# Two-phase PSUM bank layout, pairwise z-gate projection with 512-wide weights, dt folded into the decay exponent, and a new interleave of the SSD fill work

A Trainium2 kernel in Tile, reviewed for correctness before it was run.

## The reference

~~~python
import math
import jax, jax.numpy as jnp
from jax import lax
import numpy as np
D_MODEL = 1024
BATCH = 1
SEQ = 512
DEPTH = 1
ATTN_HEADS = 8
ATTN_HEAD_DIM = 64
ATTN_QK = ATTN_HEADS * 2 * ATTN_HEAD_DIM
ATTN_V = ATTN_HEADS * 2 * ATTN_HEAD_DIM
Q_BLOCK = 128
REL_BUCKETS = 32
REL_MAX_DIST = 128
SSM_EXPAND = 2
SSM_INNER = SSM_EXPAND * D_MODEL
SSM_HEAD_DIM = 64
SSM_HEADS = SSM_INNER // SSM_HEAD_DIM
SSM_GROUPS = 8
SSM_HEADS_PER_GROUP = SSM_HEADS // SSM_GROUPS
SSM_STATE = 128
SSM_CONV = 4
SSM_CHUNK = 128
SSM_CONV_DIM = SSM_INNER + 2 * SSM_GROUPS * SSM_STATE
FFN_DIM = ((8 * D_MODEL // 3 + 127) // 128) * 128
FFN_CONV = 3
N_BRANCHES = 2
IN_PROJ_SIZES = (ATTN_QK, ATTN_QK, ATTN_V, SSM_INNER, SSM_CONV_DIM, 2 * SSM_HEADS, N_BRANCHES * D_MODEL)
IN_PROJ_DIM = 2 * ATTN_QK + ATTN_V + SSM_INNER + SSM_CONV_DIM + 2 * SSM_HEADS + N_BRANCHES * D_MODEL
RMS_EPS = 1e-6
kernel_name = "hybrid_diffattn_bissd_convglu"
def rms_norm(x, w):
    xf = x.astype(jnp.float32)
    y = xf * lax.rsqrt(jnp.mean(xf * xf, axis=-1, keepdims=True) + RMS_EPS)
    return (y * w.astype(jnp.float32)).astype(x.dtype)
def split_columns(t, sizes):
    idx = np.cumsum(np.array(sizes[:-1])).tolist()
    return jnp.split(t, idx, axis=-1)
def dwconv_centred(u, w, b):
    width = w.shape[0]
    out = lax.conv_general_dilated(
        u, w[:, None, :].astype(u.dtype), window_strides=(1,),
        padding=[(width // 2, width - 1 - width // 2)],
        dimension_numbers=('NWC', 'WIO', 'NWC'), feature_group_count=u.shape[-1])
    return out + b.astype(u.dtype)
def t5_bucket(rel):
    half = REL_BUCKETS // 2
    max_exact = half // 2
    bucket = jnp.where(rel > 0, half, 0)
    n = jnp.abs(rel)
    nf = jnp.maximum(n, 1).astype(jnp.float32)
    large = max_exact + (jnp.log(nf / max_exact) / math.log(REL_MAX_DIST / max_exact)
                         * (half - max_exact)).astype(jnp.int32)
    large = jnp.minimum(large, half - 1)
    return bucket + jnp.where(n < max_exact, n, large)
def diff_attention(q, k, v, q_norm_w, k_norm_w, rel_bias, lam, lambda_init, subln_w):
    b, s, _ = q.shape
    q = rms_norm(q.reshape(b, s, ATTN_HEADS, 2, ATTN_HEAD_DIM), q_norm_w) * (ATTN_HEAD_DIM ** -0.5)
    k = rms_norm(k.reshape(b, s, ATTN_HEADS, 2, ATTN_HEAD_DIM), k_norm_w)
    v = v.reshape(b, s, ATTN_HEADS, 2 * ATTN_HEAD_DIM)
    nblk = s // Q_BLOCK
    q_blocks = jnp.moveaxis(q.reshape(b, nblk, Q_BLOCK, ATTN_HEADS, 2, ATTN_HEAD_DIM), 1, 0)
    kpos = jnp.arange(s, dtype=jnp.int32)
    table = rel_bias.astype(jnp.float32)
    def block(args):
        qb, start = args
        logits = jnp.einsum('bqhmd,bkhmd->bmhqk', qb, k, preferred_element_type=jnp.float32)
        qpos = start + jnp.arange(Q_BLOCK, dtype=jnp.int32)
        bias = table[t5_bucket(kpos[None, :] - qpos[:, None])]
        logits = logits + jnp.transpose(bias, (2, 0, 1))[None, None]
        p = jax.nn.softmax(logits, axis=-1)
        a = p[:, 0] - lam * p[:, 1]
        return jnp.einsum('bhqk,bkhe->bqhe', a.astype(v.dtype), v)
    starts = jnp.arange(nblk, dtype=jnp.int32) * Q_BLOCK
    o = lax.map(block, (q_blocks, starts))
    o = jnp.moveaxis(o, 0, 1).reshape(b, s, ATTN_HEADS, 2 * ATTN_HEAD_DIM)
    o = rms_norm(o, subln_w) * (1.0 - lambda_init)
    return o.reshape(b, s, ATTN_V)
def ssd_scan(xs, dt, a, bm, cm):
    b, s = xs.shape[:2]
    nc = s // SSM_CHUNK
    da = dt * a
    xdt = xs * dt[..., None]
    def to_chunks(t):
        return jnp.moveaxis(t.reshape(b, nc, SSM_CHUNK, *t.shape[2:]), 1, 0)
    mask = jnp.tril(jnp.ones((SSM_CHUNK, SSM_CHUNK), dtype=bool))[None, :, :, None, None]
    def step(state, inp):
        xc, dac, bc, cc = inp
        acs = jnp.cumsum(dac, axis=1)
        seg = acs[:, :, None] - acs[:, None, :]
        decay = jnp.exp(jnp.where(mask, seg, -jnp.inf))
        cb = jnp.einsum('blgn,bsgn->bgls', cc, bc)
        y = jnp.einsum('bgls,blsgr,bsgrp->blgrp', cb, decay, xc)
        y = y + jnp.einsum('blgn,bgrpn,blgr->blgrp', cc, state, jnp.exp(acs))
        to_end = jnp.exp(acs[:, -1:] - acs)
        state = state * jnp.exp(acs[:, -1])[..., None, None] + jnp.einsum('blgn,blgr,blgrp->bgrpn', bc, to_end, xc)
        return state, y
    init = jnp.zeros((b, SSM_GROUPS, SSM_HEADS_PER_GROUP, SSM_HEAD_DIM, SSM_STATE), jnp.float32)
    _, y = lax.scan(step, init, (to_chunks(xdt), to_chunks(da), to_chunks(bm), to_chunks(cm)))
    return jnp.moveaxis(y, 0, 1).reshape(xs.shape)
def bi_ssd(z, xbc, dt_raw, conv_w, conv_b, dt_bias_f, a_log_f, dt_bias_b, a_log_b, d_skip, norm_w):
    b, s, _ = z.shape
    gr = (SSM_GROUPS, SSM_HEADS_PER_GROUP)
    xbc = jax.nn.silu(dwconv_centred(xbc, conv_w, conv_b))
    xs, bm, cm = split_columns(xbc, (SSM_INNER, SSM_GROUPS * SSM_STATE, SSM_GROUPS * SSM_STATE))
    xs = xs.reshape(b, s, *gr, SSM_HEAD_DIM).astype(jnp.float32)
    bm = bm.reshape(b, s, SSM_GROUPS, SSM_STATE).astype(jnp.float32)
    cm = cm.reshape(b, s, SSM_GROUPS, SSM_STATE).astype(jnp.float32)
    dt_raw = dt_raw.astype(jnp.float32)
    dt_f = jax.nn.softplus(dt_raw[..., :SSM_HEADS] + dt_bias_f.astype(jnp.float32)).reshape(b, s, *gr)
    dt_b = jax.nn.softplus(dt_raw[..., SSM_HEADS:] + dt_bias_b.astype(jnp.float32)).reshape(b, s, *gr)
    a_f = -jnp.exp(a_log_f.astype(jnp.float32)).reshape(gr)
    a_b = -jnp.exp(a_log_b.astype(jnp.float32)).reshape(gr)
    y_f = ssd_scan(xs, dt_f, a_f, bm, cm)
    y_b = jnp.flip(ssd_scan(jnp.flip(xs, 1), jnp.flip(dt_b, 1), a_b, jnp.flip(bm, 1), jnp.flip(cm, 1)), 1)
    y = y_f + y_b + d_skip.astype(jnp.float32).reshape(gr)[..., None] * xs
    y = y.reshape(b, s, SSM_INNER) * jax.nn.silu(z.astype(jnp.float32))
    y = rms_norm(y.reshape(b, s, SSM_GROUPS, SSM_INNER // SSM_GROUPS), norm_w.reshape(SSM_GROUPS, -1))
    return y.reshape(b, s, SSM_INNER).astype(z.dtype)
def conv_glu(h, w_up, conv_w, conv_b, w_down):
    u = dwconv_centred(h @ w_up, conv_w, conv_b)
    gate, val = jnp.split(u, 2, axis=-1)
    return (jax.nn.silu(gate) * val) @ w_down
def setup_inputs(seed: int = 0) -> dict:
    key = jax.random.key(seed)
    ks = jax.random.split(key, 32)
    f32 = jnp.float32
    L = DEPTH
    def nrm(k, shape, scale):
        return jax.random.normal(k, shape, f32) * scale
    def gain(k, shape):
        return 1.0 + 0.02 * jax.random.normal(k, shape, f32)
    def dt_bias(k):
        u = jax.random.uniform(k, (L, SSM_HEADS), f32)
        dt = jnp.exp(u * (math.log(0.1) - math.log(0.001)) + math.log(0.001))
        return dt + jnp.log(-jnp.expm1(-dt))
    def a_log(k):
        return jnp.log(jax.random.uniform(k, (L, SSM_HEADS), f32, 1.0, 16.0))
    return {
        "x": jax.random.normal(ks[0], (BATCH, SEQ, D_MODEL), f32),
        "norm1_w": gain(ks[1], (L, D_MODEL)),
        "w_in": nrm(ks[2], (L, D_MODEL, IN_PROJ_DIM), D_MODEL ** -0.5),
        "q_norm_w": gain(ks[3], (L, ATTN_HEAD_DIM)),
        "k_norm_w": gain(ks[4], (L, ATTN_HEAD_DIM)),
        "rel_bias": nrm(ks[5], (REL_BUCKETS, ATTN_HEADS), 0.5),
        "lambda_q1": nrm(ks[6], (L, ATTN_HEAD_DIM), 0.1),
        "lambda_k1": nrm(ks[7], (L, ATTN_HEAD_DIM), 0.1),
        "lambda_q2": nrm(ks[8], (L, ATTN_HEAD_DIM), 0.1),
        "lambda_k2": nrm(ks[9], (L, ATTN_HEAD_DIM), 0.1),
        "subln_w": gain(ks[10], (L, 2 * ATTN_HEAD_DIM)),
        "w_attn_out": nrm(ks[11], (L, ATTN_V, D_MODEL), ATTN_V ** -0.5),
        "ssm_conv_w": nrm(ks[12], (L, SSM_CONV, SSM_CONV_DIM), SSM_CONV ** -0.5),
        "ssm_conv_b": nrm(ks[13], (L, SSM_CONV_DIM), 0.01),
        "dt_bias_f": dt_bias(ks[14]),
        "a_log_f": a_log(ks[15]),
        "dt_bias_b": dt_bias(ks[16]),
        "a_log_b": a_log(ks[17]),
        "d_skip": gain(ks[18], (L, SSM_HEADS)),
        "ssm_norm_w": gain(ks[19], (L, SSM_INNER)),
        "w_ssm_out": nrm(ks[20], (L, SSM_INNER, D_MODEL), SSM_INNER ** -0.5),
        "w_out": nrm(ks[21], (L, D_MODEL, D_MODEL), D_MODEL ** -0.5),
        "norm2_w": gain(ks[22], (L, D_MODEL)),
        "w_ffn_up": nrm(ks[23], (L, D_MODEL, 2 * FFN_DIM), D_MODEL ** -0.5),
        "ffn_conv_w": nrm(ks[24], (L, FFN_CONV, 2 * FFN_DIM), FFN_CONV ** -0.5),
        "ffn_conv_b": nrm(ks[25], (L, 2 * FFN_DIM), 0.01),
        "w_ffn_down": nrm(ks[26], (L, FFN_DIM, D_MODEL), FFN_DIM ** -0.5),
    }
def reference(x, norm1_w, w_in, q_norm_w, k_norm_w, rel_bias, lambda_q1, lambda_k1, lambda_q2, lambda_k2,
              subln_w, w_attn_out, ssm_conv_w, ssm_conv_b, dt_bias_f, a_log_f, dt_bias_b, a_log_b, d_skip,
              ssm_norm_w, w_ssm_out, w_out, norm2_w, w_ffn_up, ffn_conv_w, ffn_conv_b, w_ffn_down):
    for layer in range(DEPTH):
        lambda_init = 0.8 - 0.6 * math.exp(-0.3 * layer)
        h = rms_norm(x, norm1_w[layer])
        proj = h @ w_in[layer]
        q, k, v, z, xbc, dt_raw, gate_logits = split_columns(proj, IN_PROJ_SIZES)
        lam = (jnp.exp(jnp.sum(lambda_q1[layer].astype(jnp.float32) * lambda_k1[layer].astype(jnp.float32)))
               - jnp.exp(jnp.sum(lambda_q2[layer].astype(jnp.float32) * lambda_k2[layer].astype(jnp.float32)))
               + lambda_init)
        attn = diff_attention(q, k, v, q_norm_w[layer], k_norm_w[layer], rel_bias, lam, lambda_init,
                              subln_w[layer]) @ w_attn_out[layer]
        ssd = bi_ssd(z, xbc, dt_raw, ssm_conv_w[layer], ssm_conv_b[layer], dt_bias_f[layer], a_log_f[layer],
                     dt_bias_b[layer], a_log_b[layer], d_skip[layer], ssm_norm_w[layer]) @ w_ssm_out[layer]
        gate_attn, gate_ssd = jnp.split(gate_logits, N_BRANCHES, axis=-1)
        mixed = jax.nn.sigmoid(gate_attn) * attn + jax.nn.sigmoid(gate_ssd) * ssd
        x = x + mixed @ w_out[layer]
        x = x + conv_glu(rms_norm(x, norm2_w[layer]), w_ffn_up[layer], ffn_conv_w[layer], ffn_conv_b[layer],
                         w_ffn_down[layer])
    return x
_drawn_inputs = setup_inputs
def setup_inputs(seed=0):
    import zlib
    import numpy as np
    out = dict(_drawn_inputs(seed))
    spreads = {}
    factors = {'q_norm_w': 6.171,
     'k_norm_w': 7.848,
     'lambda_q1': 5.342,
     'lambda_k2': 8.0,
     'subln_w': 6.313,
     'ssm_conv_b': 7.442,
     'd_skip': 8.0,
     'ssm_norm_w': 5.791,
     'norm2_w': 4.326,
     'ffn_conv_b': 8.0}
    for name, (base, spread) in spreads.items():
        noise = np.random.default_rng([zlib.crc32(name.encode()), seed]).standard_normal(out[name].shape)
        drawn = base * np.exp(spread * noise) if base else spread * noise
        out[name] = __import__('jax').numpy.asarray(drawn.astype(out[name].dtype))
    for name, factor in factors.items():
        out[name] = (out[name] * factor).astype(out[name].dtype)
    return out
~~~

## The kernel before

This version passed the check below.

Parts that the change does not touch are left out, as marked.

~~~python
from contextlib import ExitStack
import concourse.bass as bass
import concourse.tile as tile
from concourse import mybir
from concourse.masks import make_identity
from concourse._compat import with_exitstack
F32 = mybir.dt.float32
F32R = mybir.dt.float32r
I32 = mybir.dt.int32
AF = mybir.ActivationFunctionType
ALU = mybir.AluOpType
AX = mybir.AxisListType
ADD, SUB, MUL, MAX, MIN = ALU.add, ALU.subtract, ALU.mult, ALU.max, ALU.min
P = 128
T = 512
D = 1024
NT = T // P
KD = D // P
HEADS = 8
GROUPS = 8
GH = 4
FFN = 2816
NF = FFN // P
EPS = 1e-6
LAMBDA_INIT = 0.2
CW = 256
HW = 512
C_Q, C_K, C_V, C_Z, C_X, C_B, C_C, C_DT, C_GA, C_GS = (
    0, 1024, 2048, 3072, 5120, 7168, 8192, 9216, 9280, 10304)
O_CW = 0
O_CB = O_CW + 4 * 32
O_SN = O_CB + 32
O_FW = O_SN + 16
O_FB = O_FW + 3 * 2 * NF
O_QN = O_FB + 2 * NF
O_KN = O_QN + 1
O_SUB = O_KN + 1
N_PP = O_SUB + 1
@with_exitstack
def hybrid_block_kernel(ctx: ExitStack, tc, x, w_in, w_attn, w_ssm, w_out, w_up, w_down,
                        pp_d, nw_d, rows_d, hd_d, relb_d, onehot_d, out, dbg=None):
    nc = tc.nc
    PS = bass.MemoryType.PSUM
    def pool(name, side="left", **kw):
        return tc.tile_pool(name=name, bufs=1, side=side, **kw)
    cpool = ctx.enter_context(pool("consts"))
    wpool = ctx.enter_context(pool("weights"))
    yopool = ctx.enter_context(pool("yo"))
    dram = ctx.enter_context(tc.tile_pool(name="dram", bufs=1, space=bass.MemoryType.DRAM))
    psum = ctx.enter_context(tc.tile_pool(name="psum", bufs=1, space=PS))
    hstack = ExitStack()
    hpool = hstack.enter_context(pool("hbig"))
    V, A, G, PE, SY = nc.vector, nc.scalar, nc.gpsimd, nc.tensor, nc.sync
    uid = [0]
    def nm(s):
        uid[0] += 1
        return f"{s}_{uid[0]}"
    def f(ap):
        return ap.bitcast(F32)
    BANKS = {"mm": 3, "lg": 2, "ta": 1, "av": 1, "tq": 1}
    def bank(tag):
        return psum.tile([P, 512], F32, tag=tag, bufs=BANKS[tag], name=nm(tag))
    ident = cpool.tile([P, P], F32, name="ident")
    make_identity(nc, ident)
    pp = cpool.tile([P, N_PP], F32, name="pp")
    small = cpool
    def rstd_of(ssq, k, n):
        v = small.tile([P, k], F32, tag=f"rsv{k}", bufs=2, name=nm("rsv"))
        y = small.tile([P, k], F32, tag=f"rsy{k}", bufs=3, name=nm("rsy"))
        t = small.tile([P, k], F32, tag=f"rst{k}", bufs=2, name=nm("rst"))
        V.tensor_scalar(v, ssq, 1.0 / n, EPS, MUL, ADD)
        V.tensor_scalar(y.bitcast(I32), v.bitcast(I32), -0.5, float(0x5F3759DF), MUL, ADD)
        V.tensor_scalar(v, v, -0.5, None, MUL)
        if k == 1:
# ... lines 75 to 83 left out
    def wtile(tag, shape, dt, bufs):
        t = wpool.tile([P, 4 * CW], dt, tag=tag, bufs=bufs, name=nm(tag))
        n = shape[0] * shape[1]
        return t[:, :n].rearrange("p (k c) -> p k c", c=shape[1])
    def load_raw(srcs, k0, nk):
        raw = wtile("raw", (nk, sum(s.shape[-1] for s in srcs)), F32, 3)
        c0 = 0
        for s in srcs:
            n = s.shape[-1]
            SY.dma_start(raw[:, :, c0:c0 + n], s[:, k0:k0 + nk, :])
            c0 += n
        return raw
    class RowChunk:
        def __init__(self, srcs, nk=KD, cw=CW, share=()):
            hk = 4 * CW // cw
            self.hk, self.parts = hk, []
            for k0 in range(0, nk, hk):
                n = min(hk, nk - k0)
                raw = load_raw(srcs, k0, n)
                hi, lo = wtile("whi", (n, cw), F32R, 3), wtile("wlo", (n, cw), F32R, 3)
                A.copy(hi, raw)
                (G if k0 in share else V).tensor_tensor(lo, raw, f(hi), SUB)
                self.parts.append((hi, lo))
        def h(self, kt):
            return self.parts[kt // self.hk][0][:, kt % self.hk, :]
        def l(self, kt):
            return self.parts[kt // self.hk][1][:, kt % self.hk, :]
    class ColChunk:
        def __init__(self, srcs, nk=KD):
            raws = [(k0, min(4, nk - k0), load_raw(srcs, k0, min(4, nk - k0))) for k0 in range(0, nk, 4)]
            self.parts = []
            for j in range(2):
# ... lines 116 to 125 left out
    def wview(w):
        return w.rearrange("(kt p) c -> p kt c", p=P)
    w_in_v, w_attn_v, w_ssm_v, w_out_v, w_up_v, w_down_v = map(
        wview, (w_in, w_attn, w_ssm, w_out, w_up, w_down))
    def wcols(v, c0, n=CW):
        return v[:, :, c0:c0 + n]
    class Split:
# ... lines 133 to 136 left out
        def l(self, kt, t0=0, n=T):
            return self.lo[kt // self.per][:, kt % self.per, t0:t0 + n]
    def mm3(ps, lhi, llo, rhi, rlo, first, last):
        PE.matmul(ps, lhsT=lhi, rhs=rhi, start=first, stop=False)
        PE.matmul(ps, lhsT=lhi, rhs=rlo, start=False, stop=False)
        PE.matmul(ps, lhsT=llo, rhs=rhi, start=False, stop=last)
    def feat(w, j, act, nk=KD, k0=0):
        return last_of(feat_steps(w, j, act, nk, k0))
    def feat_steps(w, j, act, nk=KD, k0=0):
        ps = bank("mm")
        for kt in range(nk):
            mm3(ps, w.h(j, kt), w.l(j, kt), act.h(k0 + kt), act.l(k0 + kt), kt == 0, kt == nk - 1)
            yield 0.64
        return ps
    def feat2(w, j, act, nk=KD):
        ps = bank("mm")
        for t0, n in ((0, T - P), (T - P, P)):
            for kt in range(nk):
                mm3(ps[:, t0:t0 + n], w.h(j, kt), w.l(j, kt), act.h(kt, t0, n), act.l(kt, t0, n),
                    kt == 0, kt == nk - 1)
        return ps
    def token(w, act, tb, nk=KD):
        return last_of(token_steps(w, act, tb, nk))
    def token_steps(w, act, tb, nk=KD):
        ps = bank("mm")[:, :CW]
        for kt in range(nk):
            mm3(ps, act.h(kt, tb * P, P), act.l(kt, tb * P, P), w.h(kt), w.l(kt), kt == 0, kt == nk - 1)
            yield 0.32
        return ps
    def mk_h():
        return hpool.tile([P, 4, T], F32R, tag="h", bufs=4, name=nm("h"))
    def mk_yo():
        return yopool.tile([P, 2, T], F32R, tag="yo", bufs=8, name=nm("yo"))
    def mk_yb(tag="yb"):
        return yopool.tile([P, 2, T], F32, tag=tag, bufs={"yb": 4, "yo": 8}[tag], name=nm("yb"))
    def norm_transpose(xw, rstd, dst, tb, shared=False):
        for q in range(2):
            c = slice(q * 512, (q + 1) * 512)
            if shared and q:
                A.activation(xw[:, c], xw[:, c], AF.Copy, scale=rstd)
            else:
                V.tensor_scalar(xw[:, c], xw[:, c], rstd, None, MUL)
            ps = bank(("tq", "ta")[q])
            for i in range(4):
                PE.transpose(ps[:, i * P:(i + 1) * P], xw[:, (4 * q + i) * P:(4 * q + i + 1) * P], ident)
            per = dst.per
            for b in range(4 // per):
                kt = 4 * q + b * per
                src = ps[:, b * per * P:(b + 1) * per * P].rearrange("p (k t) -> p k t", t=P)
                hi = dst.hi[kt // per][:, kt % per:kt % per + per, tb * P:(tb + 1) * P]
                lo = dst.lo[kt // per][:, kt % per:kt % per + per, tb * P:(tb + 1) * P]
                A.copy(hi, src)
                V.tensor_tensor(lo, src, f(hi), SUB)
    HALVES = (slice(0, 512), slice(512, 1024))
    def run(gen):
        for _ in gen:
            pass
    def last_of(gen):
        while True:
            try:
                next(gen)
            except StopIteration as e:
                return e.value
    def weave(main, fill, ratio):
        owed = 0.0
        for _ in main:
            owed += ratio
            while owed >= 1.0:
                owed -= 1.0
                next(fill, None)
        run(fill)
    def chain(*gens):
        for g in gens:
            yield from g
    def wide(tag="yb"):
        return mk_yb(tag).rearrange("p a t -> p (a t)")
    warm = cpool.tile([P, 1], F32, name="warm")
    G.memset(warm, 0.0)
    A.activation(warm, warm, AF.Exp)
    hT = Split([mk_h(), mk_h()], [mk_h(), mk_h()], 4)
    xt = [wide() for _ in range(NT)]
    n1row = wide("yo")
    tabD = dram.tile([HEADS, 1024], F32, name="tabD")
    SY.dma_start(xt[0], x[0:P, :])
    SY.dma_start(n1row, nw_d[0:1, :].to_broadcast([P, D]))
    def norm1(tb):
        sq = wide("yo")
        ss = small.tile([P, 1], F32, tag="ss", bufs=2, name=nm("ss"))
        A.activation(sq, xt[tb], AF.Square, accum_out=ss)
        for c in HALVES:
            G.tensor_tensor(xt[tb][:, c], xt[tb][:, c], n1row[:, c], MUL)
        norm_transpose(xt[tb], rstd_of(ss, 1, D), hT, tb, shared=tb > 0)
    def col(i):
        return pp[:, i:i + 1]
    rows = cpool.tile([P, 4 * 64 + 32], F32, name="rows")
    nlam = cpool.tile([P, 1], F32, name="nlam")
    acsD = dram.tile([GROUPS, NT, 2, GH, P], F32, name="acsD")
    mixD = dram.tile([KD, P, T], F32, name="mixD")
    dtk = cpool.tile([P, NT, 64], F32, name="dtk")
    acs = cpool.tile([P, NT, 64], F32, name="acs")
    eacs = cpool.tile([P, NT, 64], F32, name="eacs")
    elast = cpool.tile([P, NT, 64], F32, name="elast")
    wst = cpool.tile([P, NT, 64], F32, name="wst")
    hd = cpool.tile([64, 2], F32, name="hd")
    na = cpool.tile([64, 1], F32, name="na")
    def table(sp):
        def big():
            return sp.tile([P, NT, CW], F32, tag="v", bufs=2, name=nm("tab")).rearrange("p t c -> p (t c)")
        oh, tb_sb = big()[:32], big()[:HEADS]
        SY.dma_start(oh, onehot_d)
        rb = sp.tile([32, HEADS], F32, name="rb")
# ... lines 248 to 253 left out
    def parameters(sp):
# ... lines 255 to 257 left out
        pr = sp.tile([P, 2, 64], F32, name="pr")
        lv = rows[:, 0:256].rearrange("p (a b d) -> p a b d", a=2, b=2)
        G.tensor_tensor(pr, lv[:, :, 0, :], lv[:, :, 1, :], MUL)
        ls = sp.tile([P, 2], F32, name="ls")
# ... lines 262 to 277 left out
    def dt_part(ap):
        wdt = ColChunk([wcols(w_in_v, C_DT, CW)])
        ps = yield from feat_steps(wdt, 0, hT)
        big = [ap.tile([P, NT, CW], F32, tag="qk", bufs=4, name=nm("dt")).rearrange("p t c -> p (t c)")
# ... lines 282 to 285 left out
        A.activation(u, xx, AF.Abs)
        A.activation(u, u, AF.Exp, scale=-1.0)
        V.tensor_scalar(t, u, 2.0, None, ADD)
        for c in range(NT):
# ... lines 290 to 296 left out
        G.tensor_tensor(p_, p_, t, MUL)
        G.tensor_scalar(xx, xx, 0.0, None, MAX)
        G.tensor_scalar(p_, p_, 2.0, None, MUL)
        G.tensor_tensor(p_, p_, xx, ADD)
# ... lines 301 to 308 left out
        for d in range(2):
            for g in range(GROUPS):
                r0 = d * 32 + g * GH
                SY.dma_start(acsD[g, :, d].rearrange("c h l -> h c l"),
                             acf[r0:r0 + GH].rearrange("h (c l) -> h c l", l=P))
        yield None
        for src, dst in ((dtf, dtk), (acf, acs)):
            ps = bank("tq")
            for c in range(NT):
                PE.transpose(ps[:, c * 64:(c + 1) * 64], src[:, c * P:(c + 1) * P], ident[:64, :64])
            V.tensor_copy(dst.rearrange("p c h -> p (c h)"), ps[:, :256])
        A.activation(eacs, acs, AF.Exp)
        sel = halves[5][:, :2 * P].rearrange("p (d l) -> p d l", d=2)
        G.memset(sel, 1.0)
        for d, row in ((0, P - 1), (1, 0)):
            G.affine_select(out=sel[:, d, :], in_=sel[:, d, :], pattern=[[0, P]], compare_op=ALU.is_equal,
                            fill=0.0, base=-row, channel_multiplier=1)
        yield None
        ps = bank("tq")
        psv = ps[:, :256].rearrange("p (c h) -> p c h", h=64)
        for d in range(2):
            for c in range(NT):
                PE.matmul(psv[:, c, d * 32:(d + 1) * 32], lhsT=sel[:, d, :], rhs=acs[:, c, d * 32:(d + 1) * 32],
                          start=True, stop=True)
        A.activation(elast, psv, AF.Exp)
        V.tensor_tensor(wst, psv, acs, SUB)
        A.activation(wst, wst, AF.Exp)
        V.tensor_tensor(wst, wst, dtk, MUL)
        V.tensor_scalar(acs, acs, -1.0, None, MUL)
    with pool("attn", side="right", reuse_waits="tile") as ap:
        pairs, v_done = {}, set()
        def project(hp, w=None):
            ssq = ap.tile([P, 2, 16], F32, tag="ssq", bufs=2, name=nm("ssq"))
            qk = []
            for i, c0 in enumerate((C_Q, C_K)):
                if i or w is None:
                    w = RowChunk([wcols(w_in_v, c0 + hp * CW)])
                qt = ap.tile([P, NT, CW], F32, tag="qk", bufs=4, name=nm("qk"))
                qk.append(qt)
                for tb in range(NT):
                    ps = yield from token_steps(w, hT, tb)
                    A.copy(qt[:, tb, :], ps)
                    sq = ap.tile([P, CW], F32, tag="sq", bufs=2, name=nm("sq"))
                    A.activation(sq, ps, AF.Square)
                    V.tensor_reduce(ssq[:, i, tb * 4:(tb + 1) * 4],
                                    sq.rearrange("p (m d) -> p m d", d=64), AX.X, ADD)
                    yield 0.0
                r = rstd_of(ssq[:, i, :], 16, 64)
                v3 = qt.rearrange("p t (m d) -> p (t m) d", d=64)
                V.tensor_tensor(v3, v3, r.unsqueeze(2).broadcast_to([P, 16, 64]), MUL)
            w = RowChunk([wcols(w_in_v, C_V + hp * CW)])
            vt = ap.tile([P, NT, CW], F32, tag="v", bufs=2, name=nm("v"))
            pairs[hp] = (qk, vt)
            for tb in range(NT):
                ps = yield from token_steps(w, hT, tb)
                A.copy(vt[:, tb, :], ps)
                yield 0.0
            v_done.add(hp)
        def head_prep(h, i, parts):
            qk, _ = pairs[h // 2]
            ps = bank("tq")
            hh = h % 2
            for tb in range(NT):
                PE.transpose(ps[:, tb * P:(tb + 1) * P], qk[i][:, tb, hh * P:(hh + 1) * P], ident)
            hi = ap.tile([P, T], F32R, tag="qkh", bufs=4, name=nm("qkh"))
            lo = ap.tile([P, T], F32R, tag="qkl", bufs=4, name=nm("qkl"))
            hv_, lv_ = (hi[:, ::-1], lo[:, ::-1]) if i == 0 else (hi, lo)
            w = col((O_QN, O_KN)[i])
            A.activation(hv_, ps, AF.Copy, scale=w)
            V.scalar_tensor_tensor(lv_, ps, w, f(hv_), MUL, SUB)
            parts.append((hi, lo))
        def head_start(h):
            bias = ap.tile([P, 896], F32, tag="bias", bufs=2, name=nm("bias"))
            SY.dma_start(bias, bass.AP(tensor=tabD.tensor, offset=tabD.offset + h * 1024, ap=[[1, P], [1, 896]]))
            osb = ap.tile([P, NT, P], F32, tag="osb", bufs=2, name=nm("osb"))
            oss = ap.tile([P, NT], F32, tag="oss", bufs=2, name=nm("oss"))
            return bias, [], osb, oss
        probs, attT = {}, {}
        def qk_softmax(h, qb, state):
            bias, ((qh, ql), (kh, kl)), _, _ = state
            mx, nmx, sm, rs = (ap.tile([P, 2], F32, tag=t, bufs=6, name=nm(t)) for t in ("mx", "nmx", "smx", "rs"))
# ... lines 390 to 396 left out
            for m in range(2):
                ps = lgs[m]
                lg = ap.tile([P, T], F32, tag="lg", bufs=10, name=nm("lg"))
# ... lines 400 to 409 left out
        def prob_transpose(h, qb):
# ... lines 411 to 413 left out
            attT[h, qb] = at = ap.tile([P, T], F32, tag="at", bufs=2, name=nm("at"))
            A.copy(at, ps)
        def times_v(h, qb, state):
# ... lines 417 to 423 left out
            sq = ap.tile([P, P], F32, tag="osq", bufs=2, name=nm("osq"))
# ... lines 425 to 439 left out
        def attend(fill):
            STAGES = {"av": 0.86, "tr": 0.43, "qk": 1.28, "end": 0.43, "prep": 0.43}
            NEVER, SLOT = 1.0e9, 1.5
# ... lines 443 to 467 left out
            def emit(stage):
# ... lines 469 to 476 left out
                elif stage == "tr":
                    prob_transpose(h, qb)
                elif stage == "av":
                    times_v(h, qb, states[h])
                else:
                    head_end(i, states[i])
                nxt[stage] += 1
            while nxt["end"] < HEADS:
# ... lines 485 to 488 left out
                if stage:
# ... lines 490 to 492 left out
                    continue
                step = next(fill, None)
                clock = min(ready.values()) if step is None else clock + step
            run(fill)
        def dt_mixed(fill, dt, lag):
            owed = lag
            for step in fill:
                yield step
                owed += step
                if owed < lag:
                    continue
                owed = 0.0
                for step in dt:
                    if step is None:
                        break
                    yield step
            run(dt)
        def gate_attn():
            for cb in range(4):
                w = ColChunk([wcols(w_in_v, C_GA + cb * CW)])
                gate_a[cb] = mk_yb()
                for j in range(2):
                    ps = yield from feat_steps(w, j, hT)
                    sigmoid_of(gate_a[cb][:, j, :], ps)
                    yield 0.0
        table(ap)
        norm1(0)
        first = project(0, RowChunk([wcols(w_in_v, C_Q)], share=(0, 4)))
        for tb in range(1, NT):
            SY.dma_start(xt[tb], x[tb * P:(tb + 1) * P, :])
        for tb in range(1, NT):
            norm1(tb)
        run(first)
        parameters(ap)
        with tc.manual_schedule(engines={mybir.EngineType.PE}):
            attend(chain(project(1), project(2), project(3), dt_mixed(gate_attn(), dt_part(ap), 26.0)))
    def attn_out():
        oT = Split(o_hi, o_lo, 2)
        for cb in range(4):
            w = ColChunk([wcols(w_attn_v, cb * CW)])
            for j in range(2):
                ps = feat(w, j, oT)
                g = gate_a[cb][:, j, :]
                V.tensor_tensor(g, ps, g, MUL)
                SY.dma_start(mixD[2 * cb + j], g)
                yield
    y_hi, y_lo = [], []
    S_acc, gate_s = [None] * 4, [None] * 4
    with pool("ssd", side="right", reuse_waits="tile") as ap:
        ctxs = {}
        def conv_silu(ps, ct, tag, bufs):
            a = ap.tile([P, T], F32, tag=tag, bufs=bufs, name=nm(tag))
            A.activation(a, ps, AF.Identity, bias=col(O_CB + ct), scale=col(O_CW + 2 * 32 + ct))
            V.scalar_tensor_tensor(a[:, 1:], ps[:, :T - 1], col(O_CW + 32 + ct), a[:, 1:], MUL, ADD)
            V.scalar_tensor_tensor(a[:, 2:], ps[:, :T - 2], col(O_CW + ct), a[:, 2:], MUL, ADD)
            V.scalar_tensor_tensor(a[:, :T - 1], ps[:, 1:], col(O_CW + 3 * 32 + ct), a[:, :T - 1], MUL, ADD)
            th = ap.tile([P, T], F32, tag="th", bufs=2, name=nm("th"))
            A.activation(th, a, AF.Tanh)
            V.scalar_tensor_tensor(a, th, 1.0, a, ADD, MUL)
            return a
        def ssd_prep(g):
            w = ColChunk([wcols(w_in_v, C_B + g * P, P), wcols(w_in_v, C_C + g * P, P)])
            BT = conv_silu(feat(w, 0, hT), 16 + g, "bc", 4)
            yield
            CT = conv_silu(feat(w, 1, hT), 24 + g, "bc", 4)
            yield
            btok = ap.tile([P, NT, P], F32, tag="btok", bufs=2, name=nm("btok"))
            ps = bank("tq")
            for c in range(NT):
                PE.transpose(ps[:, c * P:(c + 1) * P], BT[:, c * P:(c + 1) * P], ident)
            A.copy(btok.rearrange("p c n -> p (c n)"), ps)
            cb = ap.tile([P, NT, P], F32, tag="cb", bufs=2, name=nm("cb"))
            ps = bank("ta")
            for c in range(NT):
                PE.matmul(ps[:, c * P:(c + 1) * P], lhsT=BT[:, c * P:(c + 1) * P], rhs=CT[:, c * P:(c + 1) * P],
                          start=True, stop=True)
            A.copy(cb.rearrange("p c l -> p (c l)"), ps)
            w = ColChunk([wcols(w_in_v, C_X + g * CW)])
            xf = []
            for j in range(2):
                xf.append(conv_silu(feat(w, j, hT), 2 * g + j, "xf", 2))
                yield
            xtok = ap.tile([P, NT, CW], F32, tag="xtok", bufs=2, name=nm("xtok"))
            for c2 in range(2):
                ps = bank("tq")
                for ci in range(2):
                    for j in range(2):
                        c = 2 * c2 + ci
                        PE.transpose(ps[:, (2 * ci + j) * P:(2 * ci + j + 1) * P], xf[j][:, c * P:(c + 1) * P], ident)
                A.copy(xtok[:, 2 * c2:2 * c2 + 2, :].rearrange("p c n -> p (c n)"), ps)
            w = RowChunk([wcols(w_in_v, C_Z + g * CW)])
            sz = ap.tile([P, NT, CW], F32, tag="sz", bufs=2, name=nm("sz"))
            for tb in range(NT):
                ps = token(w, hT, tb)
                A.activation(sz[:, tb, :], ps, AF.Tanh, scale=0.5)
                V.scalar_tensor_tensor(sz[:, tb, :], sz[:, tb, :], 1.0, ps, ADD, MUL)
                if tb % 2:
                    yield
            ctxs[g] = (CT, btok, cb, xtok, sz)
        def ssd_group(g):
            CT, btok, cb, xtok, sz = ctxs[g]
            h0 = g * GH
            S = ap.tile([P, 6, CW], F32, tag="S", bufs=1, name=nm("S"))
            def hv(apx, c, d):
                return apx[:, c, d * 32 + h0:d * 32 + h0 + GH]
            def heads(apx):
                return apx.rearrange("p (h q) -> p h q", q=64)
            def contribution(c, dirs):
                xw = ap.tile([P, 2, CW], F32, tag="xw", bufs=2, name=nm("xw"))
                for i, d in enumerate(dirs):
                    G.tensor_tensor(heads(xw[:, i, :]), heads(xtok[:, c, :]),
                                    hv(wst, c, d).unsqueeze(2).broadcast_to([P, GH, 64]), MUL)
                ps = bank("av")
                n = len(dirs) * CW
                PE.matmul(ps[:, :n], lhsT=btok[:, c, :], rhs=xw.rearrange("p d q -> p (d q)")[:, :n],
                          start=True, stop=True)
                return ps
            def carry(dst, prev, c, d, ps):
                e = hv(elast, c, d)
                for h in range(GH):
                    s = slice(h * 64, (h + 1) * 64)
                    V.scalar_tensor_tensor(dst[:, s], prev[:, s], e[:, h:h + 1], ps[:, s], MUL, ADD)
# ... lines 615 to 624 left out
            e = hv(elast, 1, 1)
            for h in range(GH):
                s = slice(h * 64, (h + 1) * 64)
                V.scalar_tensor_tensor(S[:, 0, s], S[:, 2, s], e[:, h:h + 1], S[:, 0, s], MUL, ADD)
            yield
            yz = ap.tile([P, NT, CW], F32, tag="yz", bufs=2, name=nm("yz"))
            yss = ap.tile([P, NT], F32, tag="yss", bufs=2, name=nm("yss"))
            for c in range(NT):
                E = ap.tile([P, 2, GH, P], F32, tag="E", bufs=2, name=nm("E"))
                SY.dma_start(E.rearrange("p d h l -> p (d h l)"),
                             acsD[g, c].rearrange("(o d) h l -> o (d h l)", o=1).to_broadcast([P, 2 * GH * P]))
                for d, sgn in ((0, 1), (1, -1)):
                    G.affine_select(out=E[:, d], in_=E[:, d], pattern=[[0, GH], [sgn, P]], compare_op=ALU.is_ge,
                                    fill=-1.0e30, base=0, channel_multiplier=-sgn)
                    for h in range(GH):
                        s = d * 32 + h0 + h
                        A.activation(E[:, d, h, :], E[:, d, h, :], AF.Exp, bias=acs[:, c, s:s + 1])
                W = ap.tile([P, GH, P], F32, tag="W", bufs=2, name=nm("W"))
                for h in range(GH):
                    s = h0 + h
                    A.activation(E[:, 1, h, :], E[:, 1, h, :], AF.Copy, scale=dtk[:, c, 32 + s:33 + s])
                    V.scalar_tensor_tensor(W[:, h, :], E[:, 0, h, :], dtk[:, c, s:s + 1], E[:, 1, h, :], MUL, ADD)
                V.tensor_tensor(W, W, cb[:, c, :].unsqueeze(1).broadcast_to([P, GH, P]), MUL)
                y = yz[:, c, :]
                G.tensor_tensor(heads(y), heads(xtok[:, c, :]),
                                rows[:, 256 + h0:256 + h0 + GH].unsqueeze(2).broadcast_to([P, GH, 64]), MUL)
                py = bank("lg")[:, :CW]
                for h in range(GH):
                    s = slice(h * 64, (h + 1) * 64)
                    PE.matmul(py[:, s], lhsT=W[:, h, :], rhs=xtok[:, c, s], start=True, stop=True)
                pi = bank("lg")
                i0, dirs = ((0, (1,)), (1, (0, 1)), (3, (0, 1)), (5, (0,)))[c]
                n = len(dirs) * CW
                PE.matmul(pi[:, :n], lhsT=CT[:, c * P:(c + 1) * P],
                          rhs=S[:, i0:i0 + len(dirs), :].rearrange("p d q -> p (d q)"), start=True, stop=True)
                V.tensor_tensor(y, y, py, ADD)
                for i, d in enumerate(dirs):
                    e = hv(eacs, c, d)
                    for h in range(GH):
                        s = slice(h * 64, (h + 1) * 64)
                        V.scalar_tensor_tensor(y[:, s], pi[:, i * CW + h * 64:i * CW + (h + 1) * 64], e[:, h:h + 1],
                                               y[:, s], MUL, ADD)
                V.scalar_tensor_tensor(y, y, 0.5, sz[:, c, :], MUL, MUL)
                sq = ap.tile([P, CW], F32, tag="ysq", bufs=1, name=nm("ysq"))
                A.activation(sq, y, AF.Square, accum_out=yss[:, c:c + 1])
                yield
            r = rstd_of(yss, NT, CW)
            V.tensor_tensor(yz, yz, r.unsqueeze(2).broadcast_to([P, NT, CW]), MUL)
            hi, lo = mk_yo(), mk_yo()
            for j in range(2):
                ps = bank("tq")
                for c in range(NT):
                    PE.transpose(ps[:, c * P:(c + 1) * P], yz[:, c, j * P:(j + 1) * P], ident)
                w = col(O_SN + 2 * g + j)
                A.activation(hi[:, j, :], ps, AF.Copy, scale=w)
                V.scalar_tensor_tensor(lo[:, j, :], ps, w, f(hi[:, j, :]), MUL, SUB)
            y_hi.append(hi)
            y_lo.append(lo)
        def ssm_out(q, finish=None):
            act = Split(y_hi[2 * q:2 * q + 2], y_lo[2 * q:2 * q + 2], 2)
            for cb in range(4):
                w = ColChunk([w_ssm_v[:, 4 * q:4 * q + 4, cb * CW:(cb + 1) * CW]], 4)
                if q == 0:
                    S_acc[cb] = mk_yb()
                for j in range(2):
                    s = S_acc[cb][:, j, :]
                    ps = feat(w, j, act, 4)
                    if q == 0:
                        A.copy(s, ps)
                    elif finish:
                        finish(2 * cb + j, s, ps)
                    else:
                        V.tensor_tensor(s, ps, s, ADD)
                yield
        def gate_ssd():
            for cb in range(4):
                w = ColChunk([wcols(w_in_v, C_GS + cb * CW)])
                gate_s[cb] = mk_yb("yo")
                for j in range(2):
                    sigmoid_of(gate_s[cb][:, j, :], feat(w, j, hT))
                    yield
        first = ssd_prep(0)
        next(first)
        next(first)
        weave(attn_out(), first, 0.5)
        for g in range(GROUPS):
            fill = [ssd_prep(g + 1)] if g + 1 < GROUPS else [gate_ssd()]
            n = 6 if g + 1 < GROUPS else 8
            if g >= 2 and g % 2 == 0:
                fill.append(ssm_out(g // 2 - 1))
                n += 4
            weave(ssd_group(g), chain(*fill), n / 5)
        mixed = Split([mk_h(), mk_h()], [mk_h(), mk_h()], 4)
        def base(kt):
            m = ap.tile([P, T], F32, tag="th", bufs=2, name=nm("mixa"))
            SY.dma_start(m, mixD[kt])
            s, g = S_acc[kt // 2][:, kt % 2, :], gate_s[kt // 2][:, kt % 2, :]
            V.tensor_tensor(s, s, g, MUL)
            V.tensor_tensor(s, s, m, ADD)
        def finish(kt, s, ps):
            g = gate_s[kt // 2][:, kt % 2, :]
            V.tensor_tensor(g, ps, g, MUL)
            G.tensor_tensor(s, s, g, ADD)
            hi, lo = mixed.h(kt), mixed.l(kt)
            A.copy(hi, s)
            V.tensor_tensor(lo, s, f(hi), SUB)
        for kt in range(KD):
            base(kt)
        run(ssm_out(3, finish))
    x2 = [wide() for _ in range(NT)]
    with pool("norm2", side="right", reuse_waits="tile") as sp:
        wo = []
        for hf in range(2):
            for k0 in range(0, KD, 2):
                raw = load_raw([wcols(w_out_v, hf * HW, HW)], k0, 2)
                hi = sp.tile([P, 2, HW], F32R, name=nm("woh"))
                lo = sp.tile([P, 2, HW], F32R, name=nm("wol"))
                A.copy(hi, raw)
                V.tensor_tensor(lo, raw, f(hi), SUB)
                wo.append((hi, lo))
        n2row = sp.tile([P, D], F32, name="n2row")
        SY.dma_start(n2row, nw_d[1:2, :].to_broadcast([P, D]))
# ... lines 747 to 749 left out
        for tb in range(NT):
            ss2 = small.tile([P, 2], F32, tag="ss2", bufs=2, name=nm("ss2"))
            sq = sp.tile([P, D], F32, tag="sq", bufs=2, name=nm("sq"))
            for hf in range(2):
                ps = bank("mm")
                for kt in range(KD):
                    hi, lo = wo[4 * hf + kt // 2]
                    mm3(ps, mixed.h(kt, tb * P, P), mixed.l(kt, tb * P, P), hi[:, kt % 2, :], lo[:, kt % 2, :],
                        kt == 0, kt == KD - 1)
                c = HALVES[hf]
                V.tensor_tensor(x2[tb][:, c], ps, x2[tb][:, c], ADD)
                A.activation(sq[:, c], x2[tb][:, c], AF.Square, accum_out=ss2[:, hf:hf + 1])
            ss = small.tile([P, 1], F32, tag="ss", bufs=2, name=nm("ss"))
# ... lines 763 to 766 left out
    hstack.close()
    apool = ctx.enter_context(pool("act", reuse_waits="tile"))
    fpool = ctx.enter_context(pool("ffn", side="right", reuse_waits="tile"))
    def mk_act():
        return apool.tile([P, 2, T], F32R, tag="act", bufs=NF, name=nm("act"))
    act = Split([mk_act() for _ in range(NF // 2)], [mk_act() for _ in range(NF // 2)], 2)
    def conv3(ps, ct, tag):
        a = fpool.tile([P, T], F32, tag=tag, bufs=2, name=nm(tag))
        A.activation(a, ps, AF.Identity, bias=col(O_FB + ct), scale=col(O_FW + 2 * NF + ct))
        V.scalar_tensor_tensor(a[:, 1:], ps[:, :T - 1], col(O_FW + ct), a[:, 1:], MUL, ADD)
        V.scalar_tensor_tensor(a[:, :T - 1], ps[:, 1:], col(O_FW + 4 * NF + ct), a[:, :T - 1], MUL, ADD)
        return a
    for cb in range(NF // 2):
        wg = ColChunk([wcols(w_up_v, cb * CW)])
        gates = []
        for j in range(2):
            a = conv3((feat2 if cb == j == 0 else feat)(wg, j, h2), 2 * cb + j, "ga")
            th = fpool.tile([P, T], F32, tag="th", bufs=2, name=nm("th"))
            A.activation(th, a, AF.Tanh)
            V.scalar_tensor_tensor(a, th, 1.0, a, ADD, MUL)
            gates.append(a)
        wu = ColChunk([wcols(w_up_v, FFN + cb * CW)])
        for j in range(2):
            kt = 2 * cb + j
            a = conv3(feat(wu, j, h2), NF + kt, "va")
            V.tensor_tensor(a, a, gates[j], MUL)
            A.copy(act.h(kt), a)
            V.tensor_tensor(act.l(kt), a, f(act.h(kt)), SUB)
    banks = ("mm", "mm", "mm", "lg", "lg", "ta", "av", "tq")
    for hf in range(2):
        c0 = hf * HW
        pso = [bank(banks[4 * hf + tb]) for tb in range(NT)]
        for kt0 in range(0, NF, 2):
            wd = RowChunk([w_down_v[:, kt0:kt0 + 2, c0:c0 + HW]], 2, HW)
            for tb in range(NT):
                for kt in range(kt0, kt0 + 2):
                    mm3(pso[tb], act.h(kt, tb * P, P), act.l(kt, tb * P, P),
                        wd.h(kt - kt0), wd.l(kt - kt0), kt == 0, kt == NF - 1)
        for tb in range(NT):
            for c in (slice(c0, c0 + CW), slice(c0 + CW, c0 + HW)):
                V.tensor_tensor(x2[tb][:, c], pso[tb][:, c.start - c0:c.stop - c0], x2[tb][:, c], ADD)
                SY.dma_start(out[tb * P:(tb + 1) * P, c], x2[tb][:, c])
def _one_hot_buckets():
    import math
    import numpy as np
    half, exact, max_dist = 16, 8, 128
    rel = np.arange(-511, 513)
# ... lines 814 to 820 left out
def _pack(i):
    import numpy as np
    def cols(v):
        return np.asarray(v).reshape(-1, P).T
# ... lines 825 to 840 left out
def _build(arrays):
    import concourse.bacc as _bacc
    nc = _bacc.Bacc("TRN2", target_bir_lowering=False, num_devices=1)
    args = [nc.dram_tensor(n, a.shape, mybir.dt.from_np(a.dtype), kind="ExternalInput").ap()
            for n, a in arrays.items()]
    o = nc.dram_tensor("out_dram", (T, D), F32, kind="ExternalOutput").ap()
# ... lines 847 to 857 left out
~~~

## The change

The change splits the PSUM pool into an attention phase and a later phase, so that the later phase has four `mm` banks and no `ta` bank. The z gate is computed for two groups at once with 512-column matmuls that accumulate in four banks over four weight chunks, so each stationary load serves twice the columns. Storing `ln(dt) - acs` as the exponent's bias removes the per-head dt multiplies and the `W` tile, and the room freed holds a third `sz` buffer. The fill schedule is rebalanced: z-gate work goes beside `attn_out` and the odd groups, and two steps of the SSD gate go beside group 0.

~~~diff
--- before.py
+++ after.py
@@ -1,5 +1,6 @@
 from contextlib import ExitStack
+from itertools import islice
 import concourse.bass as bass
 import concourse.tile as tile
 from concourse import mybir
 from concourse.masks import make_identity
@@ -46,9 +47,8 @@
     cpool = ctx.enter_context(pool("consts"))
     wpool = ctx.enter_context(pool("weights"))
     yopool = ctx.enter_context(pool("yo"))
     dram = ctx.enter_context(tc.tile_pool(name="dram", bufs=1, space=bass.MemoryType.DRAM))
-    psum = ctx.enter_context(tc.tile_pool(name="psum", bufs=1, space=PS))
     hstack = ExitStack()
     hpool = hstack.enter_context(pool("hbig"))
     V, A, G, PE, SY = nc.vector, nc.scalar, nc.gpsimd, nc.tensor, nc.sync
     uid = [0]
@@ -56,11 +56,19 @@
         uid[0] += 1
         return f"{s}_{uid[0]}"
     def f(ap):
         return ap.bitcast(F32)
-    BANKS = {"mm": 3, "lg": 2, "ta": 1, "av": 1, "tq": 1}
+    phase = {}
+    def open_banks(name, **banks):
+        phase["stack"] = ExitStack()
+        phase["pool"] = phase["stack"].enter_context(
+            tc.tile_pool(name=name, bufs=1, space=PS, reuse_waits="tile"))
+        phase["banks"] = banks
     def bank(tag):
-        return psum.tile([P, 512], F32, tag=tag, bufs=BANKS[tag], name=nm(tag))
+        if tag not in phase["banks"]:
+            tag = "tq"
+        return phase["pool"].tile([P, 512], F32, tag=tag, bufs=phase["banks"][tag], name=nm(tag))
+    open_banks("psum1", mm=3, lg=2, ta=1, av=1, tq=1)
     ident = cpool.tile([P, P], F32, name="ident")
     make_identity(nc, ident)
     pp = cpool.tile([P, N_PP], F32, name="pp")
     small = cpool
@@ -175,9 +183,9 @@
             if shared and q:
                 A.activation(xw[:, c], xw[:, c], AF.Copy, scale=rstd)
             else:
                 V.tensor_scalar(xw[:, c], xw[:, c], rstd, None, MUL)
-            ps = bank(("tq", "ta")[q])
+            ps = bank(("tq", "av")[q])
             for i in range(4):
                 PE.transpose(ps[:, i * P:(i + 1) * P], xw[:, (4 * q + i) * P:(4 * q + i + 1) * P], ident)
             per = dst.per
             for b in range(4 // per):
@@ -333,9 +341,11 @@
         A.activation(elast, psv, AF.Exp)
         V.tensor_tensor(wst, psv, acs, SUB)
         A.activation(wst, wst, AF.Exp)
         V.tensor_tensor(wst, wst, dtk, MUL)
-        V.tensor_scalar(acs, acs, -1.0, None, MUL)
+        V.tensor_scalar(dtk, dtk, 1.0e-37, None, MAX)
+        A.activation(dtk, dtk, AF.Ln)
+        V.tensor_tensor(acs, dtk, acs, SUB)
     with pool("attn", side="right", reuse_waits="tile") as ap:
         pairs, v_done = {}, set()
         def project(hp, w=None):
             ssq = ap.tile([P, 2, 16], F32, tag="ssq", bufs=2, name=nm("ssq"))
@@ -525,8 +535,11 @@
         run(first)
         parameters(ap)
         with tc.manual_schedule(engines={mybir.EngineType.PE}):
             attend(chain(project(1), project(2), project(3), dt_mixed(gate_attn(), dt_part(ap), 26.0)))
+    phase["stack"].close()
+    open_banks("psum2", mm=4, lg=2, av=1, tq=1)
+    ctx.enter_context(phase["stack"])
     def attn_out():
         oT = Split(o_hi, o_lo, 2)
         for cb in range(4):
             w = ColChunk([wcols(w_attn_v, cb * CW)])
@@ -538,9 +551,9 @@
                 yield
     y_hi, y_lo = [], []
     S_acc, gate_s = [None] * 4, [None] * 4
     with pool("ssd", side="right", reuse_waits="tile") as ap:
-        ctxs = {}
+        ctxs, szs = {}, {}
         def conv_silu(ps, ct, tag, bufs):
             a = ap.tile([P, T], F32, tag=tag, bufs=bufs, name=nm(tag))
             A.activation(a, ps, AF.Identity, bias=col(O_CB + ct), scale=col(O_CW + 2 * 32 + ct))
             V.scalar_tensor_tensor(a[:, 1:], ps[:, :T - 1], col(O_CW + 32 + ct), a[:, 1:], MUL, ADD)
@@ -579,19 +592,27 @@
                     for j in range(2):
                         c = 2 * c2 + ci
                         PE.transpose(ps[:, (2 * ci + j) * P:(2 * ci + j + 1) * P], xf[j][:, c * P:(c + 1) * P], ident)
                 A.copy(xtok[:, 2 * c2:2 * c2 + 2, :].rearrange("p c n -> p (c n)"), ps)
-            w = RowChunk([wcols(w_in_v, C_Z + g * CW)])
-            sz = ap.tile([P, NT, CW], F32, tag="sz", bufs=2, name=nm("sz"))
-            for tb in range(NT):
-                ps = token(w, hT, tb)
-                A.activation(sz[:, tb, :], ps, AF.Tanh, scale=0.5)
-                V.scalar_tensor_tensor(sz[:, tb, :], sz[:, tb, :], 1.0, ps, ADD, MUL)
-                if tb % 2:
-                    yield
-            ctxs[g] = (CT, btok, cb, xtok, sz)
+            ctxs[g] = (CT, btok, cb, xtok)
+        def z_gate(g):
+            for i in range(2):
+                szs[g + i] = ap.tile([P, NT, CW], F32, tag="sz", bufs=3, name=nm("sz"))
+            pss = [bank("mm") for _ in range(NT)]
+            for k0 in range(0, KD, 2):
+                w = RowChunk([w_in_v[:, k0:k0 + 2, C_Z + g * CW:C_Z + (g + 2) * CW]], 2, HW)
+                for tb in range(NT):
+                    for kt in range(k0, k0 + 2):
+                        mm3(pss[tb], hT.h(kt, tb * P, P), hT.l(kt, tb * P, P), w.h(kt - k0), w.l(kt - k0),
+                            kt == 0, kt == KD - 1)
+                    if k0 == KD - 2:
+                        for i in range(2):
+                            sz, ps = szs[g + i][:, tb, :], pss[tb][:, i * CW:(i + 1) * CW]
+                            A.activation(sz, ps, AF.Tanh, scale=0.5)
+                            V.scalar_tensor_tensor(sz, sz, 1.0, ps, ADD, MUL)
+                yield
         def ssd_group(g):
-            CT, btok, cb, xtok, sz = ctxs[g]
+            (CT, btok, cb, xtok), sz = ctxs[g], szs[g]
             h0 = g * GH
             S = ap.tile([P, 6, CW], F32, tag="S", bufs=1, name=nm("S"))
             def hv(apx, c, d):
                 return apx[:, c, d * 32 + h0:d * 32 + h0 + GH]
@@ -638,13 +659,10 @@
                                     fill=-1.0e30, base=0, channel_multiplier=-sgn)
                     for h in range(GH):
                         s = d * 32 + h0 + h
                         A.activation(E[:, d, h, :], E[:, d, h, :], AF.Exp, bias=acs[:, c, s:s + 1])
-                W = ap.tile([P, GH, P], F32, tag="W", bufs=2, name=nm("W"))
-                for h in range(GH):
-                    s = h0 + h
-                    A.activation(E[:, 1, h, :], E[:, 1, h, :], AF.Copy, scale=dtk[:, c, 32 + s:33 + s])
-                    V.scalar_tensor_tensor(W[:, h, :], E[:, 0, h, :], dtk[:, c, s:s + 1], E[:, 1, h, :], MUL, ADD)
+                W = E[:, 0]
+                V.tensor_tensor(W, W, E[:, 1], ADD)
                 V.tensor_tensor(W, W, cb[:, c, :].unsqueeze(1).broadcast_to([P, GH, P]), MUL)
                 y = yz[:, c, :]
                 G.tensor_tensor(heads(y), heads(xtok[:, c, :]),
                                 rows[:, 256 + h0:256 + h0 + GH].unsqueeze(2).broadcast_to([P, GH, 64]), MUL)
@@ -702,19 +720,22 @@
                 gate_s[cb] = mk_yb("yo")
                 for j in range(2):
                     sigmoid_of(gate_s[cb][:, j, :], feat(w, j, hT))
                     yield
-        first = ssd_prep(0)
+        first = chain(ssd_prep(0), z_gate(0))
         next(first)
         next(first)
-        weave(attn_out(), first, 0.5)
+        weave(attn_out(), first, 0.75)
+        gates = gate_ssd()
         for g in range(GROUPS):
-            fill = [ssd_prep(g + 1)] if g + 1 < GROUPS else [gate_ssd()]
-            n = 6 if g + 1 < GROUPS else 8
-            if g >= 2 and g % 2 == 0:
+            fill = [ssd_prep(g + 1)] if g + 1 < GROUPS else [gates]
+            if g == 0:
+                fill.append(islice(gates, 2))
+            elif g % 2 == 0:
                 fill.append(ssm_out(g // 2 - 1))
-                n += 4
-            weave(ssd_group(g), chain(*fill), n / 5)
+            elif g + 1 < GROUPS:
+                fill.append(z_gate(g + 1))
+            weave(ssd_group(g), chain(*fill), 6 / 5 if g in (0, 7) else 8 / 5)
         mixed = Split([mk_h(), mk_h()], [mk_h(), mk_h()], 4)
         def base(kt):
             m = ap.tile([P, T], F32, tag="th", bufs=2, name=nm("mixa"))
             SY.dma_start(m, mixD[kt])
@@ -791,9 +812,9 @@
             a = conv3(feat(wu, j, h2), NF + kt, "va")
             V.tensor_tensor(a, a, gates[j], MUL)
             A.copy(act.h(kt), a)
             V.tensor_tensor(act.l(kt), a, f(act.h(kt)), SUB)
-    banks = ("mm", "mm", "mm", "lg", "lg", "ta", "av", "tq")
+    banks = ("mm", "mm", "mm", "mm", "lg", "lg", "av", "tq")
     for hf in range(2):
         c0 = hf * HW
         pso = [bank(banks[4 * hf + tb]) for tb in range(NT)]
         for kt0 in range(0, NF, 2):
~~~

## The check

The check is the build for the chip, then a run in the instruction-level simulator with its race detector on. The run must end, and the outputs must be finite and agree with the reference within bounds. The ways it can end:

A. it passes
B. a data race: two accesses to the same memory (SBUF, PSUM or DRAM) that nothing orders, a PSUM bank conflict among them
C. a semaphore race: a wait that different increments can meet, or an increment or clear that is not ordered with a wait and can change what the wait sees
D. deadlock or hang: instructions wait on each other for ever, whether the build finds the cycle, the simulator stops, or the run times out
E. NaN or inf turns up in an output or on the way
F. wrong values: finite, but they differ from the reference by more than the check allows
G. a read of memory that was never written or still holds another tile's data, or an access out of bounds
H. the build refuses the kernel: no space, an operand or instruction that the hardware rules do not allow, or a check of the builder such as low-precision accumulation
I. the chip stops the program with an error

## The review, before the run

**Least trusted: `z_gate(0)` woven into `attn_out`.** `z_gate` takes `pss = [bank("mm") for _ in range(NT)]`, which is all four `mm` slots of `open_banks("psum2", mm=4, ...)`. Its first step writes all four. They are released only after the Tanh and `scalar_tensor_tensor` reads at `k0 == KD - 2`, three yields later. Beside `ssd_group` this is harmless, because that generator uses only `av`, `lg` and `tq`. `attn_out`, however, calls `feat`, which takes `bank("mm")`.

Trips of `weave(attn_out(), first, 0.75)`:
- `attn_out` yields eight times. Two of `ssd_prep(0)`'s four yields are already spent.
- Fill steps fall after main yields 2, 3, 4, 6, 7 and 8.
- The third fill step ends `ssd_prep(0)` and runs z chunk 0, so the four banks are held from main yield 4.
- Code order is then: attn cb=2 (both j), z chunk 1, attn cb=3 j=0, z chunk 2, attn cb=3 j=1, z chunk 3.

The four remaining attn `feat` results cannot get an `mm` slot until z chunk 3 finishes. Tile may run ready z work ahead of them, so the weight slots decide.

`whi` and `wlo` have three slots each. A z `RowChunk` with `cw=HW` takes one of each. A `ColChunk` most likely takes one per j: its body is elided, but eight K tiles by 128 columns exactly fill a `wtile`. First-write order for `whi` is z0, a2j0, a2j1, z1, a3j0, a3j1, z2, z3.
- z0 is consumed and freed; a2j0 and a2j1 stay held, since their matmuls lack an `mm` bank.
- z1 takes the third slot, is consumed and freed.
- a3j0 takes that slot and is stuck too.
- a3j1 finds no slot. z2 has the same tag and must be first written after a3j1, so it never starts.
- `pss` needs z2 and z3, the held weights need `mm`, and `mm` needs `pss`. This is a closed cycle.

Reordering other ready work does not break it, because order within a tag is fixed. Separate `ColChunk` tags would avoid it, but at 4 KiB per tile the SBUF budget looks too tight for them.

**Checked and found safe**
- PSUM capacity: 3+2+1+1+1 and 4+2+1+1 are both eight banks, the per-partition count in the Trainium skill's PSUM page.
- Phase switch: `attend` drains its fill with `run(fill)` before `phase["stack"].close()`, so no generator keeps a phase-1 bank. `reuse_waits="tile"` orders the reuse.
- `ta` falls back to `tq` in `bank`. The `cb` matmuls and `btok` transposes then share one bank in sequence, each copied out before the next. The final `banks` tuple matches psum2.
- `sz` with three buffers: `z_gate(2)` runs beside group 1, when only `szs[1]` is live, and the pattern repeats at groups 3 and 5.
- `islice(gates, 2)` consumes exactly cb=0. Later `yo` use peaks at four gates plus four y tiles, which is eight.
- Odd-group weaves: `ssd_prep` finishes before `z_gate` starts, and the main generator takes neither `mm` nor weights.
- Accumulation: each z bank holds one group, starting at `kt == 0` and stopping at `kt == KD - 1`, with 512 columns.
- `dtk` is last used linearly in `wst` before it becomes a logarithm. `acs` is already used for `eacs` and the `sel` matmuls, and `acsD` is stored from `acf`.
- Numerics: `exp(acs[l] - acs[s] + ln dt[s])` equals the old product. The clamp at 1e-37 is a normal fp32 number, and masked entries at -1e30 still give 0. Rounding of the merged bias is about 1e-5 for sums of a few hundred.
- `W = E[:, 0]` is updated in place on one engine, after both exponentials.

Chances: A 14%, B 2%, C 1%, D 74%, E 1%, F 3%, G 1%, H 4%, I 0%.

Forecast: D.

## The result

The version deadlocked.

~~~text
DeadlockException: Deadlock detected!
Tile mm_841_4291 (needed by I-4292, InstMatmult from kernel.py::148) is waiting for a slot of tag 'mm' of pool 'psum2' (bufs=4); all of that tag's slots are held by mm_828_4241, mm_829_4242, mm_830_4243, mm_831_4244.
Tile raw_857_4475 (needed by I-4476, InstDMACopy from kernel.py::101) is waiting for a slot of tag 'raw' of pool 'weights' (bufs=3); all of that tag's slots are held by raw_846_4375, raw_847_4377, raw_853_4418.
Tile whi_850_4385 (needed by I-4387, InstTensorCopy from kernel.py::127) is waiting for a slot of tag 'whi' of pool 'weights' (bufs=3); all of that tag's slots are held by whi_837_4279, whi_839_4285, whi_848_4379.
Tile E_981_5293 (needed by I-5294, InstDMACopy from kernel.py::655) is waiting for a slot of tag 'E' of pool 'ssd' (bufs=2); all of that tag's slots are held by E_954_5092, E_974_5222.
If the tiles on a line above must be live at the same time, raise bufs= for their tag or give some of them another tag.
  line 875, in kernel: nc = _build(arrays)
  line 868, in _build: with tile.TileContext(nc, schedule_with_timeline_sim=True) as tc:
~~~

## The repair

A later version passed the same check. Against the failing version:

~~~diff
--- before.py
+++ after.py
@@ -718,29 +718,29 @@
             for cb in range(4):
                 w = ColChunk([wcols(w_in_v, C_GS + cb * CW)])
                 gate_s[cb] = mk_yb("yo")
                 for j in range(2):
                     sigmoid_of(gate_s[cb][:, j, :], feat(w, j, hT))
                     yield
         first = chain(ssd_prep(0), z_gate(0))
         next(first)
         next(first)
-        weave(attn_out(), first, 0.75)
-        gates = gate_ssd()
+        attn = attn_out()
+        weave(islice(attn, 4), first, 1.5)
         for g in range(GROUPS):
-            fill = [ssd_prep(g + 1)] if g + 1 < GROUPS else [gates]
+            fill = [ssd_prep(g + 1)] if g + 1 < GROUPS else [gate_ssd()]
             if g == 0:
-                fill.append(islice(gates, 2))
+                fill.append(attn)
             elif g % 2 == 0:
                 fill.append(ssm_out(g // 2 - 1))
             elif g + 1 < GROUPS:
                 fill.append(z_gate(g + 1))
-            weave(ssd_group(g), chain(*fill), 6 / 5 if g in (0, 7) else 8 / 5)
+            weave(ssd_group(g), chain(*fill), 8 / 5)
         mixed = Split([mk_h(), mk_h()], [mk_h(), mk_h()], 4)
         def base(kt):
             m = ap.tile([P, T], F32, tag="th", bufs=2, name=nm("mixa"))
             SY.dma_start(m, mixD[kt])
             s, g = S_acc[kt // 2][:, kt % 2, :], gate_s[kt // 2][:, kt % 2, :]
             V.tensor_tensor(s, s, g, MUL)
             V.tensor_tensor(s, s, m, ADD)
         def finish(kt, s, ps):
             g = gate_s[kt // 2][:, kt % 2, :]
~~~

## Which parts matter

Each of these was run through the same check:

- only the part of the repair at lines 727 to 732 (from `weave(attn_out(), first, 0.75)`) of the failing version: passed the check
- only the part of the repair at lines 737 to 737 (from `weave(ssd_group(g), chain(*fill), 6 / 5 if g in (0, 7) else 8 / 5)`) of the failing version: deadlocked, as before

## Why

**The lines.** `z_gate` takes every `mm` slot at once with `pss = [bank("mm") for _ in range(NT)]`; psum2 is opened with `mm=4`. It frees the slots only in the last of its four weight chunks. `weave(attn_out(), first, 0.75)` runs it beside `attn_out`, whose `feat` also takes `bank("mm")`. Both draw on `raw`, `whi` and `wlo`, with three slots each.

**The order.** At ratio 0.75, fill steps follow main yields 2, 3, 4, 6, 7 and 8. Two of `ssd_prep(0)`'s four yields were spent beforehand, so the third step, after main yield 4, ends it and runs z chunk 0.

Each `nm` call adds one to the tile number, so the numbers in the message can be counted out from the four consecutive `mm` holders:

- z chunk 0: `pss` is 828–831, then raw 832, whi 833, wlo 834.
- `attn_out` cb=2: raw 835 and 836, whi 837 and 839, results mm 841 and 842.
- z chunk 1: raw 843, whi 844.
- cb=3, j=0: raw 846 and 847, whi 848 and 850, result mm 852.
- z chunk 2: raw 853, whi 854.
- cb=3, j=1: result mm 856.
- z chunk 3: raw 857, whi 858.

**The cycle.** In code order the holders `mm_828` to `mm_831` come first and the waiter `mm_841` later.

1. `mm_841` waits for a `pss` bank, so the cb=2 weights `whi_837` and `whi_839` stay held.
2. The third `whi` slot passed from 833 to 844 to `whi_848`. Chunk 1 therefore ran ahead of the stuck cb=2 matmuls. `whi_848` then stuck as well, because its result also needs an `mm` bank.
3. `whi_850` finds no slot. It is the second half of cb=3, so raw 846 and 847 cannot be freed.
4. whi 854 of chunk 2 must be first written after `whi_850`. Hence `raw_853` stays held and `raw_857` of chunk 3 waits.
5. No `pss` bank is freed before chunk 3, which itself follows chunk 2; this closes the cycle.

The `E` line belongs to `ssd_group`, later in the code. It is most likely a consequence of prep work stuck for `mm`: `E` is held until the `py` matmuls have read `W`, and these need `cb` and `xtok`, not `sz`. The exact route is not settled, since lines of that group are left out.

**The repair.** The part at lines 727 to 732 passed alone; the ratio line alone deadlocked as before. The ratio change is balance and has nothing to do with the fault.

`weave(islice(attn, 4), first, 1.5)` limits this weave to cb=0 and cb=1, and `fill.append(attn)` moves cb=2 and cb=3 beside group 0. Fill steps are now one after yield 1, two after yield 2, one after yield 3 and two after yield 4. Chunk 0 runs after yield 2, so `pss` still overlaps the attention output. Only the single column chunk cb=1 lies between chunk 0 and chunk 3, however. It holds two `whi` slots, and chunks 1, 2 and 3 pass one after another through the third. `pss` is then freed and cb=1 gets its banks. `run(fill)` ends `z_gate(0)` before cb=2 begins.

This cures the cycle rather than hiding it, but with no spare weight slot. Returning all of `gate_ssd` to group 7 came in the same part. It was not run apart, and the cycle as counted does not involve it.

## On a chip

No chip program came out of this build: the deadlock was found while Tile assigned slots, so nothing reached a chip. The waits are a true cycle in the kernel's order rather than an objection of the checker alone, and the skill's page on debugging hangs lists an unsatisfiable set of dependencies among the causes of a hang. This rests on the tool message, the code and that page.

## The review in hindsight

The forecast was right, and so was its mechanism. The deciding step was to list the fill steps of the 0.75 weave with real numbers and then write the `whi` sequence "z0, a2j0, a2j1, z1, a3j0, a3j1, z2, z3" against three slots. It did not stop at four banks held against one wanted, because reordering could have let the z chunks run ahead. It followed the weight slots until "a3j1 finds no slot". The message shows that state: `whi_850` waits on `whi_837`, `whi_839` and `whi_848`.

It marked as a likelihood that `ColChunk` takes one `whi` per j, since that body was left out, and the tile numbers agree with it. It did not follow `raw`, which appears in the message as a further link, nor the later `E` tile. Neither omission affects the conclusion.

## What to carry to other kernels

When a generator holds every slot of a tag across its yields, list which other generators woven with it take the same tag, and write out the yield order with the real ratio. Then follow the second tag they share: reordering helps only while the holder's next tile can still get a slot, because tiles of one tag are first written in code order. Count how many tiles the blocked side places between the holder's first and last step. Here two column chunks against three slots deadlocked, and the repaired order leaves one.
